# A change to a kernel

A Trainium2 kernel in raw Bass. Each change is traced through the code before it is run; then its result is given, and at the end why.

## The inputs

From the reference program:

~~~python
D_MODEL = 2048
BATCH = 1
SEQ = 128
DEPTH = 1
DEC_BATCH = 1
DEC_SEQ = 512
PAST_LEN = 128
GRID_W = 64
N_MOD = 6
EPS = 1e-6
GLA_HEADS = 4
GLA_DK = D_MODEL // 16
GLA_DV = D_MODEL // 8
GLA_KW = GLA_HEADS * GLA_DK
GLA_VW = GLA_HEADS * GLA_DV
GLA_RANK = 16
GLA_TAU = 16.0
GLA_CHUNK = 64
SWA_HEADS = 16
SWA_KV_HEADS = 4
SWA_GROUP = SWA_HEADS // SWA_KV_HEADS
SWA_HEAD_DIM = 64
SWA_QW = SWA_HEADS * SWA_HEAD_DIM
SWA_KVW = SWA_KV_HEADS * SWA_HEAD_DIM
WINDOW = 128
SWA_BLOCK = 128
ROPE_BASE = 10000.0
N_EXPERTS = 16
EXPERT_FF = D_MODEL // 2
CAPACITY_FACTOR = 2
IN_WIDTHS = (GLA_KW, GLA_KW, GLA_VW, GLA_VW, GLA_RANK, GLA_RANK, SWA_QW, SWA_KVW, SWA_KVW, D_MODEL, D_MODEL)
IN_DIM = 2 * GLA_KW + 2 * GLA_VW + 2 * GLA_RANK + SWA_QW + 2 * SWA_KVW + 2 * D_MODEL
kernel_name = 'hybrid_gla_swa_ec_diffusion_step'
~~~

The reference program's inputs, by name, type and shape:

~~~text
x_prompt: float32 [1, 128, 2048]
x_sample: float32 [1, 512, 2048]
state_gla_fwd: float32 [1, 1, 4, 128, 256]
state_gla_bwd: float32 [1, 1, 4, 128, 256]
cache_k: float32 [1, 1, 128, 4, 64]
cache_v: float32 [1, 1, 128, 4, 64]
c: float32 [1, 2048]
c_ctx: float32 [2048]
w_mod: float32 [1, 2048, 12288]
b_mod: float32 [1, 12288]
g_norm1: float32 [1, 2048]
w_in: float32 [1, 2048, 8736]
w_dec_f: float32 [1, 16, 512]
b_dec_f: float32 [1, 512]
w_dec_b: float32 [1, 16, 512]
b_dec_b: float32 [1, 512]
g_gla: float32 [1, 1024]
attn_sink: float32 [1, 16]
w_branch_a: float32 [1, 1024, 2048]
w_branch_b: float32 [1, 1024, 2048]
w_out: float32 [1, 2048, 2048]
g_norm2: float32 [1, 2048]
w_router: float32 [1, 2048, 16]
w_exp_gate: float32 [1, 16, 2048, 1024]
w_exp_up: float32 [1, 16, 2048, 1024]
w_exp_down: float32 [1, 16, 1024, 2048]
g_final: float32 [2048]
~~~

## The kernel

This version passes the check below. Parts that the changes do not touch are left out, as marked.

~~~python
from contextlib import ExitStack
import numpy as np
import concourse.bass as bass
from concourse import mybir
F32 = mybir.dt.float32
F32R = mybir.dt.float32r
I32 = mybir.dt.int32
U32 = mybir.dt.uint32
ALU = mybir.AluOpType
ACT = mybir.ActivationFunctionType
AX = mybir.AxisListType
ds = bass.ds
P = 128
D = 2048
KT = D // P
LAT, CTX = 512, 128
TOK = LAT + CTX
NT = TOK // P
EPS = 1e-6
BANK = 512
# ... lines 21 to 27 left out
NE, FF = 16, 1024
FT = FF // P
CAP_L = 2 * LAT // NE
CAP_C = 2 * CTX // NE
CAP = CAP_L + CAP_C
# ... lines 33 to 46 left out
W_PLACE = [at for at, (kind, i) in enumerate(CHUNK_ORDER) if kind == "W"]
M_PLACE = [at for at, (kind, i) in enumerate(CHUNK_ORDER) if kind == "M"]
# ... lines 49 to 62 left out
XW = D + 16
# ... lines 64 to 82 left out
C_FROM = C_FLIP + CAP_L
C_END = C_FROM + 1
def constants():
# ... lines 86 to 88 left out
    same = i[:, None] // CH == i[None, :] // CH
# ... lines 90 to 92 left out
    before = np.where(i[None, :] >= i[:, None], 0.0, -1e30)
    after = np.where(i[None, :] <= i[:, None], 0.0, -1e30)
# ... lines 95 to 105 left out
    c[0:CAP_L, C_FLIP:C_FLIP + CAP_L] = np.eye(CAP_L)[::-1]
# ... lines 107 to 114 left out
    def step(self, ins):
        ins.then_inc(self.sem, 1)
        self.n += 1
        self.eng.wait_ge(self.sem, self.base + self.n)
# ... lines 119 to 126 left out
def build(nc, T):
# ... lines 128 to 145 left out
    with ExitStack() as ctx:
# ... lines 147 to 150 left out
        ps = ctx.enter_context(nc.psum_tensor("ps", [P, 8, BANK], F32))
# ... lines 152 to 167 left out
        gidx = sb("gidx", [CAP, 1], U32)
        sidx = sb("sidx", [CAP, 1], U32)
        part = decay
# ... lines 171 to 241 left out
        gt2 = area(28240, D)
# ... lines 243 to 253 left out
        flip = cst[0:CAP_L, C_FLIP:C_FLIP + CAP_L]
        vals, idxf = area(26496, CAP), area(26576, CAP)
        idxu = area(26656, CAP).bitcast(U32)
        xs = area(0, XW)
        xsT = area(XW, KT, CAP)
        hidT = area(XW + 1280, 4, 2 * CAP_L)
        hidT_c = area(XW + 1792, 4, 48)
        hid, hid_c = area(XW + 1984, BANK), area(XW + 1984 + BANK, BANK)
        ye = area(XW + 3008, D)
# ... lines 263 to 267 left out
        y_part = ring[0:CAP, 3, :]
        last_rows, last_prompt = exp_slot[3], exp_slot[4]
# ... lines 270 to 276 left out
        xs_first, up_half = sem("xs_first_transposed"), sem("gate_then_prompt_products_then_last_banks")
        mT_st, mT_free, mT_ld, xs_cp, hd_h = (sem("merged_stored"), sem("merged_free"), sem("merged_loaded"),
# ... lines 279 to 317 left out
        gi_cp, xs_ld, xs_tr = sem("gather_index"), sem("xs_then_last_rows_gathered"), sem("xs_transposed")
        hd_s, hd_r, hd_tr, hd_cp, ye_r, ye_st = (
            sem("gate_silu"), sem("hidden_then_last_rows_summed"), sem("hidden_transposed"), sem("hidden_copied_then_last_squares_summed"),
            sem("expert_out"), sem("expert_added"))
        y_ld, y_sq, y_r = [sem(f"states_then_y_loaded{t}") for t in range(NT)], sem("y_rooted"), sem("y_ready")
        st_ld = [y_ld[0:2], y_ld[2:4]]
        gf_ld, y_sto = sem("gfinal_loaded"), sem("y_out")
        act_step, dve_step, dve2_step, pool_step = sem("act_step"), sem("dve_step"), sem("dve_loop_step"), sem("pool_step")
        loads_issued = sem("loads_issued")
        ye_free, x1_st = sem("ye_free"), sem("x1_stored")
        def gate_split(sp, n, q, lo, hi):
            first = GATE_PIECES[q][0]
            def mod_sums(k):
                dve = sp.eng
                for r in MOD_ROWS[first + k]:
# ... lines 333 to 339 left out
                    for who in range(2):
                        acc, c = mod_acc[2 * part + who], cond32[:, row, who:who + 1]
                        if row == 0:
                            dve.tensor_scalar(acc, v, c, None, ALU.mult).then_inc(z_rd, 1)
                        else:
                            dve.wait_ge(z_rd, n * 96 + (2 * GH + 32 * part + 2 * row + who))
                            dve.scalar_tensor_tensor(acc, v, c, acc, ALU.mult, ALU.add).then_inc(z_rd, 1)
# ... lines 347 to 351 left out
        def gate1_rows(dve, i, k):
            for at, place in enumerate(GATE1_AT):
# ... lines 354 to 360 left out
                for who in range(2):
                    acc, c = gate1_acc[block][:, who, :], cond32[:, row, who:who + 1]
                    if row == 0:
                        dve.tensor_scalar(acc, v, c, None, ALU.mult).then_inc(m1_add, 1)
                    else:
                        dve.wait_ge(m1_add, 2 * at + who)
                        dve.scalar_tensor_tensor(acc, v, c, acc, ALU.mult, ALU.add).then_inc(m1_add, 1)
# ... lines 368 to 393 left out
        def copy_pT(act, u):
            for i, _ in enumerate(unit_keys(units[u][0])[1]):
# ... lines 396 to 399 left out
                act.activation(pT_of(u, i), ps[:, turned_bank(n), :], ACT.Copy).then_inc(pt_cp, 1)
        def copy_o(act, u):
            t, g = units[u]
            act.wait_ge(pv_pe, u + 1)
            act.activation(swT[:, 2 * g:2 * g + 2, t * P:(t + 1) * P],
                           ps[:, 6, 0:2 * P].rearrange("p (c q) -> p c q", c=2), ACT.Copy).then_inc(pv_cp, 1)
        def parts(*places):
            return [(k, ps[:, b, at * CAP:(at + n) * CAP].rearrange("p (k t) -> p k t", k=n)) for k, b, at, n in places]
# ... lines 408 to 418 left out
        half_rows = [slice(h * CAP_L, (h + 1) * CAP_L) for h in range(2)]
        quarter_rows = [slice(32 * g, 32 * g + CAP_C) for g in range(4)]
# ... lines 421 to 426 left out
        class Split:
            def __init__(self, eng, high):
                self.eng, self.high = eng, high
            def pieces(self, first, turn, granule, gturn, src, lo, hi, beside=None):
                for k in range(lo, hi):
                    s, g = (first + k) % SP, granule(k) if callable(granule) else granule + k // 4
                    raw = ring[:, g % SLOTS, :].rearrange("p (k n) -> p k n", k=4)[:, k % 4, :]
                    if self.high:
# ... lines 435 to 437 left out
                        self.eng.activation(spW[:, s, 0, :], raw, ACT.Copy)
                        self.eng.activation(spX[:, s, 0, :], (src[k] if type(src) is dict else src[:, k, :]), ACT.Copy).then_inc(piece_high, 1)
# ... lines 440 to 448 left out
            def first_weights(self, k):
                s, raw = k % SP, first_w[:, k // 4, (k % 4) * BANK:(k % 4 + 1) * BANK]
                if self.high:
# ... lines 452 to 454 left out
                    self.eng.activation(spW[:, s, 0, :], raw, ACT.Copy).then_inc(first_high, 1)
# ... lines 456 to 458 left out
            def first_tokens(self, k):
                s = k % SP
                if self.high:
                    self.eng.activation(spX[:, s, 0, :], hT[:, k, :], ACT.Copy).then_inc(piece_high, 1)
# ... lines 463 to 466 left out
            def second_weights(self, k):
                s, raw = k % SP, second_w[k // 4][:, (k % 4) * BANK:(k % 4 + 1) * BANK]
                if self.high:
# ... lines 470 to 472 left out
                    self.eng.activation(spW[:, s, 0, :], raw, ACT.Copy).then_inc(first_high, 1)
# ... lines 474 to 476 left out
            def second_tokens(self, k):
                s = k % SP
                if self.high:
                    self.eng.wait_ge(h_m, KT + k + 1)
                    self.eng.activation(spX[:, s, 0, :], hT[:, k, :], ACT.Copy).then_inc(piece_high, 1)
# ... lines 482 to 489 left out
        def _(sync):
# ... lines 491 to 519 left out
            for at, (kind, i) in enumerate(CHUNK_ORDER):
# ... lines 521 to 550 left out
            for j, k in enumerate((3, 6, 9)):
# ... lines 552 to 568 left out
            sync.wait_ge(xs_ld, 16)
# ... lines 570 to 581 left out
        def _(pool):
# ... lines 583 to 595 left out
            for dr, (w, b) in enumerate((("w_dec_f", "b_dec_f"), ("w_dec_b", "b_dec_b"))):
# ... lines 597 to 665 left out
            for half in range(4):
# ... lines 667 to 672 left out
                pool.tensor_tensor(arows[0:2, cols], arows[0:2, cols], g, ALU.mult).then_inc(ar_f, 1)
# ... lines 674 to 680 left out
            mod_load(arows[0:CAP_L, :], 0, 3, br_ld, CAP_L)
            mod_load(arows[CAP_L:CAP, :], 1, 3, br_ld, CAP_C)
# ... lines 683 to 718 left out
            def gather(col):
                pool.tensor_copy(gidx[:, :], col).then_inc(gi_cp, 1)
            def gather_rows():
                pool.indirect_dma_start(xs[0:CAP, :], None, h2_dram, bass.IndirectOffsetOnAxis(ap=gidx[:, :], axis=0))\
                    .then_inc(xs_ld, 16)
            pool.wait_ge(gi_cp, 1)
            gather_rows()
            pool.memset(sidx[:, :], 0).then_inc(ga_is, 1)
            pool.wait_ge(ga_is, 1)
            pool.wait_ge(xs_ld, 16)
            pool.wait_ge(mc_st, 128 + 32 * 12)
            mod_load(gt2[0:CAP_L, :], 0, 5, g2_ld, CAP_L)
            mod_load(gt2[CAP_L:CAP, :], 1, 5, g2_ld, CAP_C)
            pool.wait_ge(slot_used, SLOTS + G_OUT + 16)
            pool.dma_start(gfin, row_bcast(T["g_final"])).then_inc(gf_ld, 16)
            pool.wait_ge(tk_cp, 4)
            pool.wait_ge(xs_tr, 1)
            gather(idxT[0:CAP, 1:2])
            pool.wait_ge(gi_cp, 2)
            gather_rows()
            def add_rows(e):
                pool.wait_ge(ye_r, e + 2)
                pool.sem_inc(loads_issued, 1)
                pool.indirect_dma_start(y_dram, bass.IndirectOffsetOnAxis(ap=sidx[:, :], axis=0), ye[0:CAP, :], None,
                                        compute_op=ALU.add).then_inc(ye_st, 16)
                pool.wait_ge(ye_st, e * 16 + 16)
                pool.sem_inc(ye_free, 1)
            with pool.Fori(0, NE - 2) as e:
                pool.wait_ge(xs_tr, e + 2)
                pool.wait_ge(xs_ld, e * 16 + 32)
                gather(idxT[0:CAP, ds(e + 2, 1)])
                pool.wait_ge(gi_cp, e + 3)
                pool.sem_inc(loads_issued, 1)
                gather_rows()
                pool.tensor_copy(sidx[:, :], idxT[0:CAP, ds(e, 1)]).then_inc(pool_step, 1)
                pool.wait_ge(pool_step, e + 1)
                add_rows(e)
            pool.tensor_copy(sidx[:, :], idxT[0:CAP, NE - 2:NE - 1]).then_inc(pool_step, 1)
            pool.wait_ge(pool_step, NE - 1)
            add_rows(NE - 2)
            def load_y(t):
                pool.dma_start(yrow[t], y_dram[t * P:(t + 1) * P, :]).then_inc(y_ld[t], 16)
            pool.wait_ge(xs_tr, NE)
            load_y(0)
            pool.wait_ge(n2_h, NE + 2)
            load_y(1)
            pool.tensor_copy(sidx[:, :], idxT[0:CAP, NE - 1:NE]).then_inc(pool_step, 1)
            pool.wait_ge(pool_step, NE)
            gather(idxT[0:CAP, NE:NE + 1])
            pool.wait_ge(gi_cp, NE + 1)
            def last_landed(i):
                s, count = exp_loaded(1, 16 + i)
# ... lines 771 to 788 stand in the diff
        def _(pe):
            def slot(first, turn):
                s = first % SLOTS
                pe.wait_ge(slot_ready[s], turn * 16 + 16 * (first // SLOTS + 1))
                return ring[:, s, :]
            pe.sem_inc(slot_used, SLOTS)
            pe.sem_inc(piece_used, SP)
            pe.wait_ge(rows_ld, 80)
            n = 5 * KT
            pe.transpose(ps[:, 4, 0:n], cond[0:n, :], ident[0:n, 0:n]).then_inc(s_condT, 1)
            def h_transposes(t):
                pe.wait_ge(h_row, t + 1)
                for q in range(4):
                    if t:
                        pe.wait_ge(h_cp, 4 * (t - 1) + q + 1)
                    for k in range(4 * q, 4 * q + 4):
                        mm = pe.transpose(ps[:, q, (k % 4) * P:(k % 4 + 1) * P],
                                          xrow[:, t, k * P:(k + 1) * P], ident)
                    mm.then_inc(h_tr, 1)
            n_first = 0
            def first_granules(section, upto):
                nonlocal n_first
                while n_first < 4 * section + upto:
                    q, j = n_first // 4, n_first % 4
                    shift = q >= SECTIONS
                    for t in X_TRANSPOSE.get(n_first, ()):
                        h_transposes(t)
                    if n_first == 0:
                        pe.wait_ge(s_condS, 1)
                    v = slot(G_MOD + n_first, 0)
                    if q % SECTIONS and j == 0:
                        pe.wait_ge(s_mT_rd, q)
                    for g in range(4):
                        mm = pe.matmul(ps[32 * g:32 * g + 32, 6 if shift else 7, :], cond32[:, 4 * j + g, :],
                                       v[:, g * BANK:(g + 1) * BANK], start=(j == 0), stop=(j == 3))
                    mm.then_inc(slot_used, 1)
                    n_first += 1
            def mod_transposes(section):
                shift, q = section >= SECTIONS, section % SECTIONS
                pe.wait_ge(mr_d if shift else mr_a, q + 1)
                for b in range(4):
                    mm = pe.transpose(ps[:, 6 if shift else 7, b * P:(b + 1) * P], modrow[:, int(shift), b * P:(b + 1) * P], ident)
                mm.then_inc(s_mT, 1)
            def shift_products(q):
                pe.wait_ge(s_mT_rd, SECTIONS + q + 1)
                for g in range(4):
                    mm = pe.matmul(ps[32 * g:32 * g + 32, 7, :], sh32[:, 4 * q + g, :],
                                   first_w[:, q, g * BANK:(g + 1) * BANK], start=(q == 0), stop=(q == 3))
                if q in (0, 3):
                    mm.then_inc(c0_fix, 1)
            def fix_transposes():
                for b in range(4):
# ... lines 841 to 1099 left out
            for u, (t, g) in enumerate(units):
# ... lines 1101 to 1154 left out
            def gate_products(n, before):
                for q, (first, n_k) in enumerate(GATE_PIECES):
# ... lines 1157 to 1250 left out
            def turned_rows(i, v):
                pe.transpose(ps[0:CAP_L, 7, i * ROWS:(i + 1) * ROWS], v[0:ROWS, 0:CAP_L], ident[0:ROWS, 0:ROWS]).then_inc(tk_tr, 1)
            def prompt_rows(i, v):
                return pe.matmul(ps[CAP_L:CAP, 7, i * ROWS:(i + 1) * ROWS], v[0:ROWS, 0:CAP_C], ident[0:ROWS, 0:ROWS],
                                 start=True, stop=True)
            pe.wait_ge(tk_d, 1)
            turned_rows(0, vals)
            prompt_rows(0, vals)
# ... lines 1259 to 1261 left out
            pe.matmul(ps[0:CAP_L, 6, 0:2 * NE], flip, tkT[0:CAP_L, :, NE:2 * NE], start=True, stop=True).then_inc(tk_tr, 1)
            mm = prompt_rows(1, idxf)
            mm = pe.transpose(ps[0:CAP_C, 7, 2 * ROWS:3 * ROWS], idxf[0:ROWS, 0:CAP_C], ident[0:ROWS, 0:ROWS])
            mm.then_inc(tk_tr, 1)
            def xs_transposes(lo, hi, done, some_parts=xs_parts):
                first, to = some_parts[lo // 6]
                for k in range(lo, hi):
                    col = k % 2 * (D // 2) + k // 2 * P
                    mm = pe.transpose(to[:, k - first, :], ye[0:CAP, col:col + P], ident[0:CAP, 0:CAP])
# ... lines 1271 to 1280 left out
            for i, (lo, hi, done) in enumerate(((0, 6, tk_tr), (6, 12, xs_first), (12, KT, xs_tr))):
                pe.wait_ge(n2_h, i + 1)
                xs_transposes(lo, hi, done, first_xs_parts)
            def expert_pe(n, b, last):
# ... lines 1285 to 1296 left out
                def prompt_pair(p):
                    for k in (2 * p, 2 * p + 1):
                        for g, rows in enumerate(quarter_rows):
                            col = k % 2 * FF + g % 2 * BANK
                            mm = pe.matmul(ps[rows, 2, :], xsT[:, k, CAP_L:CAP], exp_piece(b, 2 * p + g // 2)[:, col:col + BANK],
                                           start=(k == 0), stop=(k == KT - 1), skip_group_check=True)
                    return mm
                for p in range(8):
# ... lines 1305 to 1313 left out
                    else:
                        sample_pair(p, 0).then_inc(up_half, 1)
                        prompt_pair(p).then_inc(up_half, 1)
# ... lines 1317 to 1330 left out
                def sample_down(i, c):
                    k, w = down_order[i], exp_piece(b, 16 + i)
                    for rows, tok, h in groups:
                        col, tok = (2 * h + c) * BANK, tok + k // 4 * CAP_L
                        mm = pe.matmul(ps[rows, 4 + c, :], hidT[:, k % 4, tok:tok + 32], w[:, col:col + BANK],
                                       start=(i == 0), stop=(i == FT - 1), skip_group_check=True)
                    return mm
                def prompt_down(i):
                    k, w = down_order[i], exp_piece(b, 16 + i)
                    for g, rows in enumerate(quarter_rows):
                        mm = pe.matmul(ps[rows, 6, :], hidT_c[:, k % 4, k // 4 * 32:k // 4 * 32 + CAP_C], w[:, g * BANK:(g + 1) * BANK],
                                       start=(i == 0), stop=(i == FT - 1), skip_group_check=True)
                    return mm
                pe.wait_ge(hd_cp, e * 3 + 1)
# ... lines 1345 to 1348 left out
                pe.wait_ge(hd_cp, e * 3 + 2)
                for i in range(2, FT - 2 if last else FT):
# ... lines 1351 to 1354 left out
                    if i == 2:
                        pe.wait_ge(hd_cp, e * 3 + 3)
                    prompt_down(i - 2).then_inc(exp_used, 1)
                if not last:
                    for i in range(FT - 2, FT):
                        prompt_down(i).then_inc(exp_used, 1)
                    return
                for i in range(FT - 4, FT):
                    if i == FT - 2:
                        loaded(16 + i)
                    mm = prompt_down(i)
                mm.then_inc(up_half, 1)
                for c in range(2):
                    for i in range(FT - 2, FT):
                        mm = sample_down(i, c)
                    mm.then_inc(up_half, 1)
# ... lines 1371 to 1374 left out
        def _(act):
            ch = Chain(act, act_step)
            def x_copies(t):
                for q in range(4):
                    act.wait_ge(h_tr, 4 * t + q + 1)
                    act.activation(hT[:, 4 * q:4 * q + 4, t * P:(t + 1) * P],
                                   ps[:, q, :].rearrange("p (k t) -> p k t", k=4), ACT.Copy).then_inc(h_cp, 1)
            def x_square(t):
# ... lines 1383 to 1387 left out
                act.activation(stat[:, NT + t:NT + t + 1], stat[:, t:t + 1], ACT.Sqrt, scale=1.0 / D,
                               bias=epsb[:, :]).then_inc(h_sq, 1)
            def mod_rows(section):
                act.wait_ge(slot_used, SLOTS + 4 * section + 4)
                act.activation(modrow[:, 0, :], ps[:, 7, :], ACT.Copy).then_inc(mr_a, 1)
# ... lines 1393 to 1407 left out
            def gate1_copy(i, bank, lo):
# ... lines 1409 to 1411 left out
                act.activation(modc[:, 0:2 * P], ps[:, bank, lo:lo + 2 * P], ACT.Copy).then_inc(mc_ev, 1)
            def mod_sum(n, part):
                act.wait_ge(s_mT, n * 3 + (13 + part))
                act.wait_ge(mc_st, n * 96 + (128 + 32 * part))
                act.activation(modc[:, 0:2 * P], ps[:, 7, 0:2 * P], ACT.Copy).then_inc(mc_ev, 1)
# ... lines 1417 to 1423 left out
            for i, dst in enumerate((gqT, gkT)):
                if i:
# ... lines 1426 to 1430 left out
                    act.activation(modrow[:, 0, :], ps[:, 7, :], ACT.Copy).then_inc(mr_a, 1)
# ... lines 1432 to 1436 left out
                for b in range(4):
                    bank_done(act, pj_pe, i, b, P_A + KT * i + KT - 1)
                    act.activation(dst[:, b, 0:TA], ps[:, b, 0:TA], ACT.Copy).then_inc(pj_ev, 1)
                bank_done(act, pj_pe, i, 4, P_A + KT * i + KT - 1)
                act.activation(dst[:, :, TA:TOK], ps[:, 4:6, :].rearrange("p b (c t) -> p (b c) t", c=2), ACT.Copy)\
# ... lines 1442 to 1445 left out
            act.activation(gaT[0:n, 0:LAT], ps[0:n, 6, :], ACT.Copy).then_inc(ga_ev, 1)
            act.activation(gaT[0:n, LAT:TOK], ps[0:n, 7, 0:CTX], ACT.Copy).then_inc(ga_ev, 1)
            def gla_abs_exp(h):
# ... lines 1449 to 1455 left out
                for dr in range(2):
                    a = act.activation(tz2[dr], tz2[dr], ACT.Exp, scale=-1.0)
# ... lines 1458 to 1461 left out
            def gla_exps(s):
# ... lines 1463 to 1468 left out
                act.activation(xq4[s % 4], tB[s], ACT.Exp, scale=1.0 / TAU)
                act.activation(xk2[s % 2], tB[s], ACT.Exp, scale=-1.0 / TAU)
                act.activation(decay[:, s % 4, :], tB[s].rearrange("p (c t) -> p c t", t=CH)[:, :, 0 if s % 2 else CH - 1],
                               ACT.Exp, scale=1.0 / TAU).then_inc(g_e, 1)
            def key_copies(s, part):
# ... lines 1474 to 1477 left out
                act.activation(ks2[s % 2][:, lo:lo + n], ps[:, 4, 0:n], ACT.Copy).then_inc(kt_cp, 1)
            def out_copies(h):
                for i, b in enumerate((2, 1, 0)):
# ... lines 1481 to 1483 left out
                    act.activation(og[:, h, 2 * b:2 * b + n, :], src, ACT.Copy).then_inc(o_ev, 1)
# ... lines 1485 to 1489 left out
            for i in range(2):
# ... lines 1491 to 1501 left out
                for b in range(NT):
                    bank_done(act, pj_pe, 2 + i, b, P_A + KT * (2 + i) + KT - 1)
                    act.activation(gv[:, b, i * BANK:(i + 1) * BANK], ps[:, b, :], ACT.Copy).then_inc(pj_ev, 1)
# ... lines 1505 to 1523 left out
            act.activation(rs_gla[:, :], rs_gla[:, :], ACT.Sqrt, scale=1.0 / GV, bias=epsb[:, :]).then_inc(o_sq, 1)
            for c in range(3):
                for k in range(AHEAD, KT):
# ... lines 1527 to 1530 left out
                    if c and 0 <= b < NT:
                        act.wait_ge(gr_tr, (c - 1) * NT + b + 1)
                        act.activation(oT[:, 4 * (c - 1):4 * c, b * P:(b + 1) * P],
                                       ps[:, 5 + b % 2, :].rearrange("p (k t) -> p k t", k=4), ACT.Copy).then_inc(gr_cp, 1)
# ... lines 1535 to 1542 left out
            for b in range(NT):
# ... lines 1544 to 1546 left out
                act.activation(kd[:, :, 0, :], kp, ACT.Copy).then_inc(k_dup, 1)
                act.activation(kd[:, :, 1, :], kp, ACT.Copy).then_inc(k_dup, 1)
                if b == NT - 1:
                    act.activation(krow_out, ps[:, b, 0:SKV * HD], ACT.Copy).then_inc(k_dup, 1)
                act.activation(svr[:, b, :], ps[:, b, SKV * HD:2 * SKV * HD], ACT.Copy).then_inc(pj_ev, 1)
            for k in range(AHEAD, KT):
# ... lines 1553 to 1555 left out
                if k >= 6 and k % 3 == 0:
                    g = (k - 6) // 3
                    act.wait_ge(k_tr, g + 1)
                    act.activation(skT[:, g, 0:LAT], ps[:, 6, :], ACT.Copy).then_inc(k_cp, 1)
                    act.activation(skT[:, g, LAT:TOK + P], ps[:, 7, 0:2 * P], ACT.Copy).then_inc(k_cp, 1)
            for i in range(2):
# ... lines 1562 to 1567 left out
                for b in range(4):
                    bank_done(act, pj_pe, 7 + i, b, P_A + KT * (7 + i) + KT - 1)
                    act.activation(swT[:, 4 * i + b, 0:TA], ps[:, b, 0:TA], ACT.Copy).then_inc(pj_ev, 1)
                bank_done(act, pj_pe, 7 + i, 4, P_A + KT * (7 + i) + KT - 1)
                act.activation(swT[:, 4 * i:4 * i + 4, TA:TOK], ps[:, 4:6, :].rearrange("p b (c t) -> p (b c) t", c=2),
                               ACT.Copy).then_inc(pj_ev, 1)
            def softmax_exps(u):
                blocks = unit_keys(units[u][0])[1]
                sf = soft[:, u % 2]
                for j in range(GRP):
                    act.wait_ge(sc_mx, u * (GRP + 1) + j + 1)
                    s = S_of(u)[:, j, 0:len(blocks) * P]
                    act.activation(s, s, ACT.Exp, bias=sf[:, 0, j:j + 1], scale=-1.0, accum_out=sf[:, 2, j:j + 1])
# ... lines 1581 to 1598 left out
            def merged_copy(n, b):
                act.wait_ge(mt_pe, n * NT + (b + 1))
                act.activation(mTc[:, :, b * P:(b + 1) * P],
                               ps[:, 5 + b % 3, :].rearrange("p (k t) -> p k t", k=4), ACT.Copy).then_inc(mt_cp, 1)
# ... lines 1603 to 1658 left out
            for c in range(4):
                to = x1T[c][:, :, TOK:TOK + 2] if c < 3 else kept
                a = act.activation(to, shifts[:, 4 * c:4 * c + 4, :], ACT.Copy)
            ch.step(a)
            act.sem_inc(n2_cp, 1)
            def copy_x1T(c):
                for t in range(NT):
                    i = NT * c + t
                    act.wait_ge(n2_tr, i + 2)
                    act.activation(x1T[c][:, :, t * P:(t + 1) * P],
                                   ps[:, X1_BANKS[i % 6], :].rearrange("p (k t) -> p k t", k=4), ACT.Copy).then_inc(n2_cp, 1)
            copy_x1T(0)
            copy_x1T(1)
            copy_x1T(2)
            act.wait_ge(lg_pe, 1)
            act.activation(x1T[3][:, :, TOK:TOK + 2], kept[:, :, :], ACT.Copy)
            copy_x1T(3)
            act.wait_ge(n2_sq, 1)
            act.activation(stat[:, NT:2 * NT], stat[:, 0:NT], ACT.Sqrt, scale=1.0 / D, bias=epsb[:, :]).then_inc(n2_sq, 1)
            act.wait_ge(lg_pe, 4)
            act.activation(lgT[:, LAT:TOK + 2], ps[:, 1, 0:CTX + 2], ACT.Copy).then_inc(lg_cp, 1)
            act.wait_ge(lg_pe, 5)
            act.activation(lgT[:, 0:LAT], ps[:, 0, :], ACT.Copy).then_inc(lg_cp, 1)
            act.wait_ge(af_e, 1)
            act.activation(aff[:, 0, 0:NT], aff[:, 0, 0:NT], ACT.Exp).then_inc(af_e, 1)
            act.wait_ge(x1_st, 16 * 4)
            act.wait_ge(n2_st, 16 * 6)
            def copy_xs(part):
                dst, src = part
                act.activation(xsT[:, dst:dst + src.shape[1], :], src, ACT.Copy).then_inc(xs_cp, 1)
            def copy_hid(e, part):
                act.wait_ge(hd_tr, e * 3 + (part + 1))
                dst, src = hid_parts[part]
                act.activation(dst, src, ACT.Copy).then_inc(hd_cp, 1)
            def silu(e):
                act.wait_ge(up_half, e * 2 + 1)
                act.activation(hid, ps[:, 0, :], ACT.Silu).then_inc(hd_s, 1)
                act.wait_ge(up_half, e * 2 + 2)
                act.activation(hid_c[64:112, :], ps[0:48, 2, :], ACT.Silu).then_inc(hd_s, 1)
            for i, done in enumerate((tk_tr, xs_first, xs_tr)):
                act.wait_ge(done, 1 if i else 5)
                copy_xs(first_xs_parts[i])
            def y_square(t):
                act.wait_ge(y_ld[t], 16 * GH // 2 + 16 if t < 4 else 16)
                if t < 2:
                    act.wait_ge(xs_cp, 3 * NE)
                    act.wait_ge(ye_r, NE)
                    junk = ps[:, 4:8, :]
                else:
                    act.wait_ge(hd_cp, 3 * NE)
                    junk = ps[:, 0:4, :]
                ch.step(act.activation(junk.rearrange("p b n -> p (b n)"), yrow[t], ACT.Square, accum_out=stat[:, t:t + 1]))
                act.activation(stat[:, NT + t:NT + t + 1], stat[:, t:t + 1], ACT.Sqrt, scale=1.0 / D,
                               bias=epsb[:, :]).then_inc(y_sq, 1)
            def expert_act(e, last):
                if last:
                    for t in range(2):
                        y_square(t)
                silu(e)
# ... lines 1718 to 1725 stand in the diff
                    copy_xs(xs_parts[i])
                act.wait_ge(xs_tr, e + 2)
                copy_xs(xs_parts[2])
            with act.Fori(0, NE - 1) as e:
                expert_act(e, False)
            expert_act(NE - 1, True)
            for i, n in enumerate((0, 2, 1, 3)):
                act.wait_ge(hd_r, 3 * NE + i + 1)
                act.activation(ps[0:CAP, n, :], ye[0:CAP, n * BANK:(n + 1) * BANK], ACT.Square,
                               accum_out=part[0:CAP, n, 0:1]).then_inc(hd_h, 1)
# ... lines 1736 to 1741 stand in the diff
            dve.memset(cond32[:, :, :], 0.0).then_inc(s_cond0, 1)
            dve.memset(aff[:, 0, NT, :], -1.0)
            dve.memset(gate1_ones, 1.0).then_inc(m1_add, 1)
            dve.memset(epsb[:, :], EPS).then_inc(s_eps, 1)
            dve.sem_inc(pj_ev, NT)
            dve.sem_inc(gt_dve, NT)
            dve.sem_inc(wo_rd, NT)
            dve.sem_inc(gr_cp, 2)
            dve.sem_inc(mt_cp, 1)
            dve.sem_inc(mT_free, 1)
            dve.sem_inc(ye_free, 1)
            dve.sem_inc(ye_r, 1)
            for t in range(NT):
                if t + 1 in DVE_SQUARES:
                    dve.wait_ge(x_ld[t + 1], 16)
                    dve.tensor_tensor_reduce(junk2, xrow[:, t + 1, :], xrow[:, t + 1, :], 1.0, 0.0, ALU.mult, ALU.add,
                                             stat[:, t + 1:t + 2]).then_inc(s_eps, 1)
                r = stat[:, NT + t:NT + t + 1]
                dve.wait_ge(h_sq, t + 1)
                ch.step(dve.reciprocal(r, r))
                dve.tensor_scalar(xrow[:, t, :], xrow[:, t, :], r, None, ALU.mult).then_inc(h_row, 1)
            dve.wait_ge(s_condS, 1)
            dve.tensor_copy(bgT, ps[:, 4, 2 * KT:5 * KT]).then_inc(s_bg, 1)
            dve.wait_ge(s_bg, 1)
            dve.memset(sh32, 0.0)
            def mod_columns(bank):
                return ps[:, bank, :].rearrange("p (b g c) -> p b c g", b=4, g=4)[:, :, 0:2, :]
            def scale(section):
                dve.wait_ge(s_mT, section + 1)
                at = slice(KT + 4 * section, KT + 4 * section + 4)
                v = modT[:, at, :]
                dve.tensor_reduce(v, mod_columns(7), AX.X, ALU.add).then_inc(s_mT_rd, 1)
                dve.wait_ge(s_mT_rd, section + 1)
                ch.step(dve.tensor_tensor(v, v, bgT[:, at].unsqueeze(2).to_broadcast([P, 4, 2]), ALU.add))
                gain = bgT[:, 2 * KT + 4 * section:2 * KT + 4 * section + 4].unsqueeze(2).to_broadcast([P, 4, 2])
                ch.step(dve.scalar_tensor_tensor(v, v, 1.0, gain, ALU.add, ALU.mult))
            def shift(section):
                dve.wait_ge(slot_used, SLOTS + 4 * (SECTIONS + section) + 4)
                dve.tensor_copy(modrow[:, 1, :], ps[:, 6, :]).then_inc(mr_d, 1)
                dve.wait_ge(s_mT, SECTIONS + section + 1)
                at = slice(4 * section, 4 * section + 4)
                v = modT[:, at, :]
                ch.step(dve.tensor_reduce(v, mod_columns(6), AX.X, ALU.add))
                ch.step(dve.tensor_tensor(v, v, bgT[:, at].unsqueeze(2).to_broadcast([P, 4, 2]), ALU.add))
                dve.tensor_copy(sh32[:, at, 0:2], v).then_inc(s_mT_rd, 1)
            def scale_tokens(k):
                for who, v in enumerate((hT[:, k, 0:LAT], hT[:, k, LAT:TOK])):
                    a = dve.tensor_scalar(v, v, modT[:, KT + k, who:who + 1], None, ALU.mult)
                a.then_inc(h_m, 1)
            def shift_tokens(k):
                for who, v in enumerate((hT[:, k, 0:LAT], hT[:, k, LAT:TOK])):
                    a = dve.tensor_scalar(v, v, modT[:, k, who:who + 1], None, ALU.add)
                a.then_inc(h_m, 1)
            sp = Split(dve, False)
            for section in range(SECTIONS):
                lo, hi = 4 * section, 4 * section + 4
                scale(section)
# ... lines 1799 to 1821 left out
            def gla_sums(s):
# ... lines 1823 to 1830 left out
                a = dve.tensor_tensor_scan(sums, cst[:, C_RST:C_RST + TOK], tg, 0.0, ALU.mult, ALU.add)
# ... lines 1832 to 1841 left out
            for i in range(2):
                for k in range(KT):
# ... lines 1844 to 1854 left out
                    if not i and 4 <= k < 8:
                        for who, v in enumerate((gqT[:, k - 4, 0:LAT], gqT[:, k - 4, LAT:TOK])):
# ... lines 1857 to 1859 left out
            def gla_scaled(s):
# ... lines 1861 to 1863 left out
                ch.step(dve.tensor_tensor(xk, gkT[:, h, :], xk, ALU.mult))
                if s:
                    dve.wait_ge(kt_pe, 2 * s)
                dve.tensor_tensor(kd.rearrange("p (c t) -> p c t", t=CH), xk.rearrange("p (c t) -> p c t", t=CH),
                                  decay[:, s % 4, :].unsqueeze(2).to_broadcast([P, NCH, CH]), ALU.mult)
                dve.scalar_tensor_tensor(xq, gqT[:, h, :], float(GK) ** -0.5, xq, ALU.mult, ALU.mult).then_inc(g_m, 1)
            def intra_masks(s, part):
# ... lines 1871 to 1879 left out
                if dr and part:
                    ch.step(a)
                    both = aTm[:, h % 2, :].rearrange("p (t q) -> p t q", t=NT)
                    a = dve.scalar_tensor_tensor(both, ident.unsqueeze(1).to_broadcast([P, NT, P]), 1.0, both,
                                                 ALU.add, ALU.mult)
                a.then_inc(at_cp, 1)
            def state_chain(s, lo, hi):
# ... lines 1887 to 1890 left out
                for u in range(lo, hi):
# ... lines 1892 to 1905 left out
                    dve.scalar_tensor_tensor(st[:, dr, dst, :], before, decay[:, s % 4, c:c + 1], U,
                                             ALU.mult, ALU.add).then_inc(s_up, 1)
                    dve.wait_ge(s_up, 9 * s + u + 1)
            def out_copies(h):
                for i, b in enumerate((2, 1, 0)):
# ... lines 1911 to 1933 left out
            ch.step(dve.reciprocal(rs_gla[:, :], rs_gla[:, :]))
            def gated_row(c, b):
# ... lines 1936 to 1939 left out
                for hh in range(2):
                    h = 2 * c + hh
                    a = dve.scalar_tensor_tensor(o[:, hh * GV:(hh + 1) * GV], og[:, h, b, :],
                                                 rs_gla[:, b * GH + h:b * GH + h + 1],
                                                 glag[:, h * GV:(h + 1) * GV], ALU.mult, ALU.mult)
                ch.step(a)
                dve.tensor_tensor(o, o, sil[:, b, :], ALU.mult).then_inc(gr_o, 1)
# ... lines 1947 to 1953 left out
            def rope(v, free, done, halves=(0, 1)):
                if 0 in halves:
                    dve.wait_ge(*free)
                    dve.stream_shuffle(rp[:, 1, :], v, [(i + HD // 4) % (HD // 2) for i in range(HD // 2)])
                    ch.step(dve.tensor_tensor(rp[:, 0, :], v, cst[:, C_COS:C_COS + LAT], ALU.mult))
                if 1 in halves:
                    ch.step(dve.tensor_tensor(rp[:, 1, :], rp[:, 1, :], cst[:, C_SIN:C_SIN + LAT], ALU.mult))
# ... lines 1961 to 1993 left out
            def softmax_back(u):
# ... lines 1995 to 1999 left out
                ch.step(dve.reciprocal(sf[:, 4, :], sf[:, 2, :]))
                for j in range(GRP):
                    s = S_of(u)[:, j, 0:nk]
                    a = dve.tensor_scalar(s, s, sf[:, 4, j:j + 1], None, ALU.mult)
                a.then_inc(sc_n, 1)
            ch.step(dve.tensor_scalar(sink[:, :], sink[:, :], -1.0, None, ALU.mult))
# ... lines 2006 to 2022 left out
            def gates_dve(n, last):
# ... lines 2024 to 2026 left out
                for b in range(NT):
                    bank_done(dve, gt_pe, n * 4 + 1, b, n * 48 + (P_GATE + sum(GATE_PIECES[1]) - 1))
                    dve.wait_ge(gt_act, n * 10 + (b + 1))
                    dve.tensor_tensor(mrow[:, b, :], ps[:, b, :], sg[:, b, :], ALU.mult).then_inc(gt_dve, 1)
# ... lines 2031 to 2037 left out
                for b in range(NT):
                    bank_done(dve, gt_pe, n * 4 + 3, b, n * 48 + (P_GATE + sum(GATE_PIECES[3]) - 1))
                    dve.wait_ge(gt_act, n * 10 + (NT + b + 1))
                    dve.tensor_tensor(mtmp[b], ps[:, b, :], sg[:, b, :], ALU.mult).then_inc(dve2_step, 1)
# ... lines 2042 to 2047 left out
            def scale_x1(n, b):
                cols, who = slice(n * BANK, (n + 1) * BANK), b // 4
                to = x1[:, b, cols] if n < 3 else xa3[:, b, :]
                dve.tensor_tensor(to, x1[:, b, cols], A2c[n % 2][:, who, :], ALU.mult).then_inc(x1_sc, 1)
            for n in range(4):
# ... lines 2053 to 2066 left out
                for b in range(NT):
                    bank_done(dve, wo_pe, n, b, n * KT + (P_OUT + KT - 1))
                    dve.tensor_tensor(wtmp[:, b, :], ps[:, b, :], gt1[:, b // 4, n * BANK:(n + 1) * BANK], ALU.mult).then_inc(wo_rd, 1)
# ... lines 2070 to 2080 left out
            for t in range(NT):
                v = x1[:, t, 3 * BANK:]
                dve.tensor_tensor_reduce(modc[:, :], v, v, 1.0, 0.0, ALU.mult, ALU.add, part[:, 3, PLACE[t]:PLACE[t] + 1]).then_inc(sq_part, 1)
# ... lines 2084 to 2087 left out
            dve.reciprocal(r, r).then_inc(n2_sq, 1)
# ... lines 2089 to 2093 left out
            ch.step(dve.tensor_tensor(a0, lg, r.unsqueeze(2).to_broadcast([P, NT, NE]), ALU.mult))
# ... lines 2095 to 2101 left out
            ch.step(dve.reciprocal(a1[:, :, 2], a1[:, :, 1]))
            dve.tensor_tensor(a0, a0, a1[:, :, 2:3].to_broadcast([P, NT, NE]), ALU.mult).then_inc(af_r, 1)
# ... lines 2104 to 2107 left out
            for r in range(CAP_L // 8):
                v = vals[0:ROWS, 8 * r:8 * r + 8]
                if r < CAP_L // 8 - 1:
# ... lines 2111 to 2115 left out
                ch.step(dve.match_replace(a, v, a, -1.0) if r < CAP_L // 8 - 1 else found)
            dve.tensor_scalar(idxf[0:ROWS, 0:CAP_L], idxu[0:ROWS, 0:CAP_L], cst[0:ROWS, C_FROM:C_FROM + 1], None, ALU.add)\
               .then_inc(tk_d, 1)
            dve.wait_ge(tk_tr, 2)
            dve.tensor_copy(tkT[0:CAP_L], ps[0:CAP_L, 7, 0:2 * ROWS].rearrange("p (v c) -> p v c", v=2)).then_inc(tk_d, 1)
            dve.wait_ge(tk_d, 3)
            dve.wait_ge(tk_tr, 3)
            first, turned = tkT[0:CAP_L, :, 0:NE], ps[0:CAP_L, 6, 0:2 * NE].rearrange("p (v c) -> p v c", v=2)
            ch.step(dve.tensor_tensor(tkD[0:CAP_L], first, turned, ALU.subtract))
            ch.step(dve.scalar_tensor_tensor(tkI[0:CAP_L, :], tkD[0:CAP_L, 0, :], 0.0, tkD[0:CAP_L, 1, :], ALU.is_ge, ALU.mult))
            ch.step(dve.tensor_tensor(tkI[0:CAP_L, :], tkI[0:CAP_L, :], turned[:, 1, :], ALU.add))
            dve.tensor_copy(gidx[0:CAP_L, :], tkI[0:CAP_L, 0:1])
            dve.wait_ge(tk_tr, 4)
            dve.tensor_copy(gidx[CAP_L:CAP, :], ps[CAP_L:CAP, 7, 5 * NE:5 * NE + 1]).then_inc(gi_cp, 1)
            ch.step(dve.tensor_copy(tkT[CAP_L:CAP], ps[CAP_L:CAP, 7, 0:2 * ROWS].rearrange("p (v c) -> p v c", v=2)))
            dve.tensor_copy(idxT[0:CAP_L, 0:NE], tkI[0:CAP_L, 0:NE])
            dve.tensor_copy(idxT[CAP_L:CAP, 0:NE], tkT[CAP_L:CAP, 1, 2 * NE:]).then_inc(tk_cp, 1)
            ch.step(dve.tensor_scalar(tkP[0:CAP_C, :], ps[0:CAP_C, 7, 2 * ROWS + ROWS - 1:3 * ROWS], -float(LAT), None, ALU.add))
            dve.memset(idxT[:, NE:NE + 1], 0).then_inc(tk_cp, 1)
            dve.wait_ge(tk_cp, 2)
            dve.tensor_copy(idxT[0:CAP_C, NE:NE + 1], tkP[0:CAP_C, :]).then_inc(tk_cp, 1)
            ch.step(dve.memset(gateT[:, 1, :], 0.0))
            for rows in half_rows:
                dve.tensor_tensor(gateT[rows, 0, :], first[:, 0, :], turned[:, 0, :], ALU.max)
            dve.tensor_copy(gateT[quarter_rows[2], 1, :], tkT[CAP_L:CAP, 0, 2 * NE:])
            dve.tensor_copy(gateT[quarter_rows[3], 1, :], tkT[CAP_L:CAP, 0, 2 * NE:]).then_inc(tk_cp, 1)
            def hid_products(e, col):
                dve.wait_ge(hd_s, e * 2 + 2)
                v = hid_c[64:112, :]
                dve.scalar_tensor_tensor(v, v, gateT[64:112, 1, col], ps[64:112, 2, :], ALU.mult, ALU.mult).then_inc(hd_r, 1)
                dve.wait_ge(exp_used, e * EXP_G + 16)
                for half in range(2):
                    v = hid[:, half * 2 * P:(half + 1) * 2 * P]
                    dve.scalar_tensor_tensor(v, v, gateT[:, 0, col], ps[:, 1, half * 2 * P:(half + 1) * 2 * P],
                                             ALU.mult, ALU.mult).then_inc(hd_r, 1)
            def sample_rows(h, c):
                lo = (2 * h + c.start) * BANK
                cols = slice(lo, lo + (c.stop - c.start) * BANK)
                src = ps[half_rows[h], 4 + c.start:4 + c.stop, :].rearrange("p b n -> p (b n)")
                return dve.tensor_tensor(ye[0:CAP_L, cols], src, gt2[0:CAP_L, cols], ALU.mult)
            def prompt_rows(g):
                cols = slice(g * BANK, (g + 1) * BANK)
                return dve.tensor_tensor(ye[CAP_L:CAP, cols], ps[quarter_rows[g], 6, :], gt2[CAP_L:CAP, cols], ALU.mult)
            def norm_xs(lo, hi):
                def halves(v):
                    return v[0:CAP, lo:hi].rearrange("r (m k) -> r k m", k=2)
                to = ye[0:CAP, :].rearrange("r (k m) -> r k m", k=2)[:, :, lo // 2:hi // 2]
                dve.scalar_tensor_tensor(to, halves(xs), xs[0:CAP, D:D + 1], halves(arows), ALU.mult, ALU.add).then_inc(n2_h, 1)
            dve.wait_ge(br_ld, 64)
            dve.wait_ge(ga_is, 1)
            dve.wait_ge(xs_ld, 16)
            norm_xs(0, 768)
            norm_xs(768, 1536)
            norm_xs(1536, D)
            def y_scale(t):
                dve.wait_ge(gf_ld, 16)
                dve.wait_ge(y_sq, t + 1)
                r = stat[:, NT + t:NT + t + 1]
                ch.step(dve.reciprocal(r, r))
                dve.scalar_tensor_tensor(yrow[t], yrow[t], r, gfin, ALU.mult, ALU.mult).then_inc(y_r, 1)
            def last_expert_dve(e):
# ... lines 2177 to 2213 stand in the diff
                norm_xs(0, D)
                hid_products(e, ds(e, 1))
                dve.wait_ge(exp_used, e * EXP_G + EXP_G)
                dve.wait_ge(xs_tr, e + 2)
                dve.wait_ge(g2_ld, 32)
                for g in range(4):
                    prompt_rows(g)
                for h in range(2):
                    a = sample_rows(h, slice(0, 2))
                a.then_inc(ye_r, 1)
            with dve.Fori(0, NE - 1) as e:
                expert_dve(e)
            last_expert_dve(NE - 1)
INS = ["x_prompt", "x_sample", "state_gla_fwd", "state_gla_bwd", "cache_k", "cache_v", "c", "c_ctx", "w_mod", "b_mod",
       "g_norm1", "w_in", "w_dec_f", "b_dec_f", "w_dec_b", "b_dec_b", "g_gla", "attn_sink", "w_branch_a",
       "w_branch_b", "w_out", "g_norm2", "w_router", "w_exp_gate", "w_exp_up", "w_exp_down", "g_final"]
OUTS = [("y_prompt", (1, CTX, D)), ("y_sample", (1, LAT, D)), ("ns_fwd", (1, 1, GH, GK, GV)),
        ("ns_bwd", (1, 1, GH, GK, GV)), ("nk", (1, 1, CTX, SKV, HD)), ("nv", (1, 1, CTX, SKV, HD))]
def kernel(**inputs):
    import concourse.bacc as bacc
    from concourse.bass_utils import run_bass_kernel_spmd
    nc = bacc.Bacc("TRN2", target_bir_lowering=False, num_devices=1)
    arrays = {name: np.ascontiguousarray(inputs[name]) for name in INS}
    arrays["consts"] = constants()
    T = {name: nc.dram_tensor(name, a.shape, F32, kind="ExternalInput").ap() for name, a in arrays.items()}
    for name, shape in OUTS:
        T[name] = nc.dram_tensor(name, shape, F32, kind="ExternalOutput").ap()
    build(nc, T)
    r = run_bass_kernel_spmd(nc, [arrays], core_ids=[0])
    return tuple(r.results[0][name] for name, _ in OUTS)
~~~

## The check

Each version is built for the chip and then run in the instruction-level simulator with its race detector on. The run must end, and the outputs must be finite and agree with the reference within bounds. A version can fail by a data race, a semaphore race, a deadlock, NaN or inf, wrong values, a read of memory that it has not written, or a refusal by the build. The simulator fills memory that was never written with NaN and refuses most reads of bytes that still belong to an earlier tile.

## Change 1, to the kernel above

~~~diff
--- before.py
+++ after.py
@@ -771,18 +771,25 @@
                 pool.wait_ge(s, (NE // 2 - 1) * (32 * 2 * EXP_G // ESLOTS) + count)
             last_landed(FT - 6)
             pool.wait_ge(exp_used, (NE - 1) * EXP_G + 12)
-            for t in range(2, NT):
+            load_y(2)
+            last_landed(FT - 4)
+            for t in range(3, NT):
                 load_y(t)
             pool.indirect_dma_start(y_part, None, y_dram, bass.IndirectOffsetOnAxis(ap=sidx[:, :], axis=0)).then_inc(xs_ld, 16)
-            last_landed(FT - 4)
-            for t in range(NT):
+            def store_y(t):
                 pool.wait_ge(y_r, t + 1)
                 pool.dma_start(y_of[t], yrow[t]).then_inc(y_sto, 16)
+            for t in range(3):
+                store_y(t)
+            pool.wait_ge(hd_h, 1)
+            pool.tensor_tensor(ye[CAP_L:CAP, :], ye[CAP_L:CAP, :], gt2[CAP_L:CAP, :], ALU.mult).then_inc(pool_step, 1)
+            for t in range(3, NT):
+                store_y(t)
             pool.wait_ge(y_sto, 16 * NT)
             pool.wait_ge(y_r, NT + 1)
             pool.indirect_dma_start(x_out[0], bass.IndirectOffsetOnAxis(ap=sidx[0:CAP_L, :], axis=0), last_rows[0:CAP_L, :], None)\
                 .then_inc(y_sto, 16)
-            pool.wait_ge(y_r, NT + 2)
+            pool.wait_ge(hd_h, 7)
             pool.indirect_dma_start(x_out[1], bass.IndirectOffsetOnAxis(ap=gidx[0:CAP_C, :], axis=0), last_prompt[0:CAP_C, :],
                                     None).then_inc(y_sto, 16)
         @block.tensor
@@ -1718,8 +1725,14 @@
                 for part in range(3):
                     copy_hid(e, part)
                 if last:
-                    for t in range(2, NT):
+                    for t in range(2, 4):
                         y_square(t)
+                    act.wait_ge(up_half, 2 * NE + 1)
+                    act.wait_ge(ye_free, NE)
+                    for g in range(4):
+                        a = act.activation(ye[CAP_L:CAP, g * BANK:(g + 1) * BANK], ps[quarter_rows[g], 6, :], ACT.Copy)
+                    a.then_inc(hd_h, 1)
+                    y_square(4)
                     return
                 for i in range(2):
                     act.wait_ge(xs_first, e * 2 + (i + 2))
@@ -1736,6 +1749,8 @@
             act.wait_ge(hd_cp, 3 * NE + 1)
             act.activation(part[0:CAP, 1, 1:2], part[0:CAP, 0, 1:2], ACT.Sqrt, scale=1.0 / D,
                            bias=epsb[0:CAP, :]).then_inc(hd_h, 1)
+            act.wait_ge(hd_cp, 3 * NE + 2)
+            act.activation(last_prompt[0:CAP_C, :], last_rows[CAP_L:CAP, :], ACT.Copy, scale=part[CAP_L:CAP, 1, 1:2]).then_inc(hd_h, 1)
         @block.vector
         def _(dve):
             ch = Chain(dve, dve_step)
@@ -2177,37 +2192,38 @@
                 for t in range(2):
                     y_scale(t)
                 hid_products(e, slice(e, e + 1))
-                for t in range(2, NT):
+                for t in range(2, 4):
                     y_scale(t)
                 dve.wait_ge(ye_free, e + 1)
-                dve.wait_ge(xs_ld, 16 * (NE + 1))
                 def add_part(i, n):
                     cols = slice(n * BANK, (n + 1) * BANK)
                     dve.wait_ge(ye_r, NE + i + 1)
                     dve.tensor_tensor(ye[0:CAP, cols], ye[0:CAP, cols], y_part[:, cols], ALU.add).then_inc(hd_r, 1)
                 quarters = (0, 2, 1, 3)
-                dve.wait_ge(up_half, 2 * NE + 1)
-                for g in range(4):
-                    prompt_rows(g)
                 for i, n in enumerate(quarters):
                     if i % 2 == 0:
                         dve.wait_ge(up_half, 2 * NE + 2 + i // 2)
                     sample_rows(n // 2, slice(n % 2, n % 2 + 1)).then_inc(ye_r, 1)
+                    if i == 1:
+                        y_scale(4)
+                dve.wait_ge(pool_step, NE + 1)
+                dve.wait_ge(xs_ld, 16 * (NE + 1))
+                for i, n in enumerate(quarters):
                     add_part(i, n)
                 for i, n in enumerate(quarters):
                     cols = slice(n * BANK, (n + 1) * BANK)
                     dve.wait_ge(hd_r, 3 * NE + i + 1)
                     a = dve.tensor_tensor(last_rows[0:CAP, cols], ye[0:CAP, cols], gfin[0:CAP, cols], ALU.mult)
                 ch.step(a)
-                dve.wait_ge(hd_h, 4)
+                dve.wait_ge(hd_h, 5)
                 dve.tensor_reduce(part[0:CAP, 0, 1:2], part[0:CAP, :, 0:1].rearrange("p c t -> p t c"), AX.X, ALU.add)\
                    .then_inc(hd_cp, 1)
-                dve.wait_ge(hd_h, 5)
+                dve.wait_ge(hd_h, 6)
                 r = part[0:CAP, 1, 1:2]
-                ch.step(dve.reciprocal(r, r))
+                dve.reciprocal(r, r).then_inc(hd_cp, 1)
+                dve.wait_ge(hd_cp, 3 * NE + 2)
                 v = last_rows[0:CAP_L, :]
                 dve.tensor_scalar(v, v, r[0:CAP_L, :], None, ALU.mult).then_inc(y_r, 1)
-                dve.tensor_scalar(last_prompt[0:CAP_C, :], last_rows[CAP_L:CAP, :], r[CAP_L:CAP, :], None, ALU.mult).then_inc(y_r, 1)
             def expert_dve(e):
                 dve.wait_ge(xs_ld, e * 16 + 32)
                 dve.wait_ge(ye_free, e + 1)
~~~

### Trace

1. The diff, in order.
- Pool: `load_y(2)`, then `last_landed(FT - 4)`, then loads 3 and 4 and the `y_part` gather. Stores 0 to 2 follow, then `wait_ge(hd_h, 1)`, a Pool multiply on `ye[CAP_L:CAP]` with `gt2` (`pool_step`), and stores 3 and 4. The prompt scatter waits on `hd_h` 7 instead of `y_r` 7.
- ACT, last expert: `y_square` 2 and 3, waits on `up_half` and `ye_free`, four copies from PSUM bank 6 into `ye` rows 64:80 (`hd_h`), `y_square(4)`.
- ACT, tail: a wait on `hd_cp`, then a scaled copy into `last_prompt` (`hd_h`).
- DVE: `y_scale(4)` moves after the second sample quarter; `prompt_rows` and its wait go; all `add_part` calls follow all sample quarters; the `xs_ld` wait moves down; `hd_h` thresholds become 5 and 6; the reciprocal increments `hd_cp`; the prompt `tensor_scalar` goes.

2. Constants: CAP_L = 2*512/16 = 64, CAP_C = 2*128/16 = 16, CAP = 80, NE = 16, NT = 5.

3. Does `hd_h` count correctly? The old thresholds 4 and 5 matched four squares and a root, so it begins at 0. ACT alone increments it in the printed lines: bank-6 copies give 1, squares 2 to 5, root 6, prompt copy 7. DVE waits 5 before the reduce and 6 before the reciprocal; Pool waits 1 and 7. Each threshold names one increment.

4. Does `hd_cp` count correctly? `copy_hid` gives 3 per expert, 48 in all. The reduce makes 49, the reciprocal 50. ACT waits 49 before the root and 50 before the scaled copy; DVE waits 50 before its own read of `r`. The Trainium skill's Vector page warns that a same-engine read after write needs a semaphore, and this wait replaces the removed `ch.step`. The two incrementers are chained, since DVE reaches 49 only after ACT's squares.

5. `pool_step`: 14 loop trips, then NE - 1 = 15, then NE = 16, now 17. DVE waits `NE + 1` = 17. `y_r`: five `y_scale` calls give 5, the sample result gives 6; Pool waits `NT + 1` = 6. Nothing printed still expects 7 there.

6. `ye_r`: DVE's initial 1 plus 15 experts gives 16; sample quarters give 17 to 20. `add_part(i, n)` waits 17 + i, already met after all four quarters, and quarter i is the one that reached that count. The order (0, 2, 1, 3) is shared, so columns match.

7. Are ACT's writes to `ye` rows 64:80 early? `ye` was last written by DVE for expert 14 and read by `add_rows(14)`. `ye_free` is 1 initially plus 15 adds = 16, and each increment follows `wait_ge(ye_st, ...)`. ACT waits 16, so the accumulate DMA has read the rows. The earlier transposes of normalized rows from `ye` were finished before DVE wrote expert 14's output (`wait_ge(xs_tr, e + 2)`), a chain that reaches ACT through `ye_r` and Pool.

8. Is bank 6 complete? `up_half` has two increments per expert, 32; the final `prompt_down` makes 33 = `2 * NE + 1`, ACT's wait. PE afterwards writes only `ps[rows, 4 + c, :]`, banks 4 and 5, and DVE reads those two banks. ACT in bank 6 meets neither engine. Its input starts at 0, 32, 64, 96 and output at 64, all quadrant starts; reading PSUM and writing SBUF is legal for ACT. Only the last of four copies increments, and the Trainium skill's PSUM page gives ScalarE a strict FIFO queue with engine-attached updates at completion.

9. Is `gt2` loaded when Pool reads rows 64:80? Pool shows no direct `g2_ld` wait. DVE did `wait_ge(g2_ld, 32)` inside each earlier expert before `a.then_inc(ye_r, 1)`, and Pool waited `ye_r` in `add_rows`. That chain orders both loads ahead of Pool's read. The multiply uses SBUF operands only, as GpSimd requires, with the same partitions for all three, so no Q7 core reads another's rows. DVE meanwhile writes `ye[0:CAP_L]`, disjoint partitions.

10. Can DVE read those rows too soon? `wait_ge(pool_step, NE + 1)` and `wait_ge(xs_ld, 16 * (NE + 1))` both precede every `add_part`. Gathers: one, one, 14 in the loop, then `y_part`, 17 times 16 = 272, matching the wait. Sample quarters never touch `y_part`. The removed wait on `up_half` 33 is covered by 34 on the same PE stream.

11. Is there a cycle? Pool needs `last_landed(FT - 4)` before issuing load 3. That weight load depends on expert progress; the printed PE lines wait on `hd_cp` and weights, and ACT's `copy_hid` precedes `y_square(2)`. So PE advances without loads 3 and 4. `exp_loaded` itself is left out, but the same landing wait stood in the old Pool stream before its stores.
ACT then takes `y_square` 2 and 3 and the copies. Pool's stores 0 to 2 need `y_r` 3, and DVE reaches it before its `ye_free` wait. Pool waits `hd_h` 1, multiplies, then store 3 needs `y_r` 4 from `y_scale(3)`, also before `ye_free`. Store 4 needs `y_scale(4)`, which needs ACT's `y_square(4)`, after the copies and after `y_ld[4]`; Pool issued that load before any store. DVE's wait for `pool_step` 17 comes after `y_scale(4)` and needs only stores 0 to 2 and `hd_h` 1. The chain ends.

12. Moved `y_square(4)`: its junk is banks 0 to 3, after `hd_cp` 48, so DVE's last reads of banks 1 and 2 are behind it. The later squares write these banks from ACT itself.

13. Buffers reused: load 3, load 4 and the gather now come after a further landing wait, and `exp_used` 12 of the last expert still precedes them, so they are later than before. `last_rows` is written by DVE after `up_half` 35.

14. The scaled copy: input `last_rows[CAP_L:CAP]`, written before `ch.step(a)`; scale `part[64:80, 1, 1:2]`, the reciprocal behind `hd_cp` 50; output `last_prompt[0:16]`. The ScalarE page allows a per-partition pointer scale. DVE scales rows 0:64 only at that time. `last_prompt` overlays an expert slot, but ACT's wait follows DVE's wait on `up_half` 35, so PE's reads are over. The prompt scatter waits `hd_h` 7, the copy's own increment, and follows `y_sto` 80, so plain row stores have landed.

15. Arithmetic: rows 64:80 become the bank-6 product times `gt2`, plus `y_part`, as before, with the same norm and gain.

16. Weighing: counts close, no cycle is visible, and all operands are legal. The riskiest new access is Pool's in-place multiply on `ye[CAP_L:CAP]`, closed by `pool.wait_ge(hd_h, 1)` before and `dve.wait_ge(pool_step, NE + 1)` after; its `gt2` read rests on the transitive `ye_r` chain. The forecast is a pass, with residual doubt in the omitted slot layout and load code.

Verdict before the run: it passes the check (chance of passing: 85 in 100).

### Result

The version failed with a data race.

~~~text
RaceCondition: Serialization hazard (Pool instruction with Q7 core 4 reading SBUF partitions 64-79 then Pool instruction with Q7 core 0 reading SBUF partitions 64-79): the earlier instruction completes at semaphore $231 >= 272 and engine Pool has only waited for $231 >= 256 when the current instruction issues; two Q7 cores both reading, or both writing, the same 16 SBUF partitions at the same time can corrupt data and hang the Pool engine (seen on trn2 hardware). Make the Pool engine wait for the earlier instruction's completion before it issues the current one.
Earlier instruction:
I-1354 :  PL DMACopy out=[dt.float32@ring_set+6144:[[8192, 80], [1, 2048]]] in=[dt.float32@y_rows_set:[[2048, 640], [1, 2048]], dt.uint32@sidx_set:[[1, 80], [1, 1]], R[Pool_last_index_1352]] queue=qPoolDynamic mode=Copy oob_is_err=True cce_op=AluOpType.bypass single_packet=False ant_dge_precooked=False  update:S[xs_then_last_rows_gathered]+=16
Current instruction:
I-1362 :  PL TensorTensor wait:S[last_rows_squared]>=1 out=[dt.float32@ar_set+1943504:[[30288, 16], [1, 2048]]] in=[dt.float32@ar_set+1943504:[[30288, 16], [1, 2048]], dt.float32@ar_set+1966672:[[30288, 16], [1, 2048]]] op=AluOpType.mult  update:S[pool_step]++1
~~~

## Trying a fix

The message sets two Pool instructions against each other. The earlier is the `y_part` gather, whose index operand is `sidx`; by the message its Q7 core 4 reads 64-79. The current one is the multiply on `ye[CAP_L:CAP]`: cores count from the operand's start partition, 64, so core 0 reads the same 64-79. Step 9 assumed equal operand partitions were enough. The gather is the seventeenth on `xs_ld` and completes at 272; Pool has only waited for 256. `wait_ge(hd_h, 1)` follows ACT's copies and says nothing of the gather, and the 272 wait stands only on DVE. The added `pool.tensor_tensor` set it off. Pool itself must wait for 272 before issuing it; placing that wait directly before the multiply leaves stores 0 to 2 free of it.

~~~diff
--- before.py
+++ after.py
@@ -783,4 +783,5 @@
                 store_y(t)
             pool.wait_ge(hd_h, 1)
+            pool.wait_ge(xs_ld, 16 * (NE + 1))
             pool.tensor_tensor(ye[CAP_L:CAP, :], ye[CAP_L:CAP, :], gt2[CAP_L:CAP, :], ALU.mult).then_inc(pool_step, 1)
             for t in range(3, NT):
~~~

Pool now waits for the gather's full count before core 0 touches partitions 64-79. The gather was issued earlier on Pool and needs nothing later from it, so no cycle arises. Earlier Pool index copies are covered by `gi_cp` and `pool_step` waits, and add DMAs by `ye_st`. The later scatters follow Pool's wait for `y_r` 6, which DVE raises only after its wait for `pool_step` 17, so the multiply is complete before them. The remaining risk is a second fault in omitted layout, hidden by this one; a pass is likelier. Chance of passing: 87 in 100.

The patched version passed the check.

The run confirms that Pool's own wait for the gather ends the reported overlap and that no second fault showed; the patched version was not run on a chip. The patch cures the fault. It gives up the overlap of the `y_part` gather with the multiply and puts stores 3 and 4 behind that gather. DVE's own `xs_ld` wait is kept, though `pool_step` 17 now covers it.

## Why change 1 failed

The message itself gives the rule: two Q7 cores that both read, or both write, the same 16 SBUF partitions at once can corrupt data and hang the Pool engine, so Pool must wait for the earlier instruction's completion. Before the change no Pool compute instruction followed this gather. A chip could be harmed: the message says the hazard was seen on trn2 hardware. No harm from this kernel was shown, because the check runs in the simulator.

The trace in hindsight. Step 9 went wrong. It closed the Pool multiply with "with the same partitions for all three, so no Q7 core reads another's rows", which compares the operands of one instruction only. It never looked at the earlier Pool instruction that reads `sidx[:, :]`.

The printed code showed the neighbour: gather, three stores, `wait_ge(hd_h, 1)`, multiply, with no Pool wait on `xs_ld` between them. Step 10 counted 272 correctly but gave that wait to DVE alone; no step asked which wait covered Pool. Step 16 then named the right instruction as riskiest and closed it by `hd_h` and by a DVE wait, neither of which completes the gather for Pool.

To carry over. When a Pool instruction can be issued before an earlier one completes, check whether two different Q7 cores would both read, or both write, the same 16 SBUF partitions, counting a compute instruction's Q7 cores from its operand's start partition. If so, Pool must wait for the earlier one's completion before it issues the later one. Another engine's wait serves only if Pool then waits for something that follows it.
